# A change to a kernel

A Trainium2 kernel in raw Bass. Each change is traced through the code before it is run; then its result is given, and at the end why.

## The inputs

From the reference program:

~~~python
D_MODEL = 1024
BATCH = 1
SEQ = 512
DEPTH = 1
GDN_HEADS = 8
GDN_DK = 128
GDN_DV = 128
GDN_CONV = 4
GDN_CHUNK = 64
DSA_HEADS = 8
DSA_KV_HEADS = 2
DSA_DH = 128
IDX_HEADS = 8
IDX_DIM = 64
TOPK_MAX = 256
Q_BLOCK = 128
D_FF = 2816
FFN_CONV = 3
EPS = 1e-6
GDN_QK_W = GDN_HEADS * GDN_DK
GDN_V_W = GDN_HEADS * GDN_DV
GDN_CONV_CH = 2 * GDN_QK_W + GDN_V_W
DSA_Q_W = DSA_HEADS * DSA_DH
DSA_KV_W = DSA_KV_HEADS * DSA_DH
IDX_Q_W = IDX_HEADS * IDX_DIM
IN_SPLITS = (GDN_CONV_CH, GDN_V_W, GDN_HEADS, GDN_HEADS,
             DSA_Q_W, DSA_KV_W, DSA_KV_W, IDX_Q_W, IDX_DIM, IDX_HEADS,
             D_MODEL, D_MODEL)
N_IN = GDN_CONV_CH + GDN_V_W + 2 * GDN_HEADS + DSA_Q_W + 2 * DSA_KV_W + IDX_Q_W + IDX_DIM + IDX_HEADS + 2 * D_MODEL
DEPTH_2 = 2
N_A = DEPTH_2 // 2
N_B = DEPTH_2 - N_A
RMS_EPS = 1e-6
FOX_HEADS = 16
FOX_HEAD_DIM = D_MODEL // FOX_HEADS
FOX_WIDTH = FOX_HEADS * FOX_HEAD_DIM
MLA_HEADS = 16
MLA_NOPE = 64
MLA_ROPE = 32
MLA_V = 64
def setup_inputs(seed=0):
    out = dict(first_inputs(seed))
    for name, value in second_inputs(seed + 1).items():
        if name != "x":
            out[name + "_2"] = value
    return out
def setup_inputs(seed=0):
    import zlib
    import numpy as np
    out = dict(_drawn_inputs(seed))
    spreads = {}
    factors = {'gdn_norm_g': 6.115,
     'idx_k_norm_g': 5.148,
     'branch_gate_b': 8.0,
     'norm2_g': 3.099,
     'ffn_conv_b': 2.92,
     'attn_norm_2': 4.992,
     'ffn_norm_2': 2.843,
     'kv_norm_2': 8.0,
     'ckv_norm_2': 8.0,
     'cq_norm_2': 8.0,
     'final_norm_2': 2.79}
    for name, (base, spread) in spreads.items():
        noise = np.random.default_rng([zlib.crc32(name.encode()), seed]).standard_normal(out[name].shape)
        drawn = base * np.exp(spread * noise) if base else spread * noise
        out[name] = __import__('jax').numpy.asarray(drawn.astype(out[name].dtype))
    for name, factor in factors.items():
        out[name] = (out[name] * factor).astype(out[name].dtype)
    return out
~~~

## The kernel

This version passes the check below. Parts that the changes do not touch are left out, as marked.

~~~python
from contextlib import ExitStack
import numpy as np
import concourse.bass as bass
from concourse import mybir
F32 = mybir.dt.float32
F32R = mybir.dt.float32r
BF16 = mybir.dt.bfloat16
I32 = mybir.dt.int32
ACT = mybir.ActivationFunctionType
ALU = mybir.AluOpType
AX = mybir.AxisListType.X
P = 128
# ... lines 13 to 19 left out
GH = 8
# ... lines 21 to 29 left out
SEGS = [("misc", 1, 8), ("gk", 8, 8), ("gq", 8, 8), ("gv", 8, 8), ("zga", 16, 8),
# ... lines 31 to 36 left out
BASE, KT, CNT = {}, {}, {}
_n = 0
for _name, _c, _k in SEGS:
    BASE[_name], CNT[_name], KT[_name] = _n, _c, _k
    _n += _c
PANELS = _n
KT_OF = [k for _, c, k in SEGS for _ in range(c)]
# ... lines 44 to 55 left out
NORMS = {"norm1": (8, "x", True), "ikn": (0, "h", True), "norm2": (8, "x", True), "final1": (0, "h", True),
# ... lines 57 to 65 left out
XR, YR, YH, SQ, NROW, NTMP, NHI = {}, {}, {}, {}, {}, {}, {}
# ... lines 67 to 86 left out
def build(nc, I, out):
    with ExitStack() as ctx:
        def sb(name, shape, dt=F32):
            return ctx.enter_context(nc.sbuf_tensor("b_" + name, shape, dt))
        def sem(name):
            return ctx.enter_context(nc.semaphore(name))
# ... lines 93 to 116 left out
        pb = [ctx.enter_context(nc.psum_tensor(f"bank{i}", [P, T], F32)) for i in range(8)]
# ... lines 118 to 126 left out
        def V(name, c=0, rows=slice(0, P)):
            if isinstance(c, int):
                return vec[rows, VO[name] + c:VO[name] + c + 1]
            return vec[rows, bass.ds(c + VO[name], 1)]
# ... lines 131 to 150 left out
        w_hi, w_lo, mm_done, out_free = sem("panel_hi"), sem("panel_lo"), sem("products_done"), sem("bank_read")
# ... lines 152 to 158 left out
        def wait(eng, s, v, base=0):
            if isinstance(v, int) and v <= 0:
                return
            eng.wait_ge(s, v + base if base else v)
# ... lines 163 to 170 left out
        def load(sp, seg, after=None):
            kt, base = KT[seg], BASE[seg]
            def step(n, t, q, r):
# ... lines 174 to 179 left out
        def split_hi(act, n, half, par, kt):
            act.wait_ge(w_raw[par], (half + 1) * 16)
            cols = slice(0, kt * P)
            if n in PARTED:
                act.wait_ge(p_mm, PARTED.index(n) + 1)
                act.activation(wh[:, par, 0:CUT * P], raw[:, par, 0:CUT * P], ACT.Copy).then_inc(p_hi, 1)
                cols = slice(CUT * P, kt * P)
            wait(act, mm_done, n - 1)
            act.activation(wh[:, par, cols], raw[:, par, cols], ACT.Copy).then_inc(w_hi, 1)
        def split_lo(dve, n, half, par, kt):
            dve.wait_ge(w_hi, n + 1)
            cols = slice(CUT * P if n in PARTED else 0, kt * P)
            dve.tensor_tensor(wl[:, par, cols], raw[:, par, cols], wh[:, par, cols].bitcast(F32),
                              ALU.subtract).then_inc(w_lo, 1)
# ... lines 194 to 207 left out
        def split_and(eng, split, seg, post, post_first=False):
            base = BASE[seg]
            def step(n, t, q, r):
                par = (base + r) % 2
                if split is split_lo and n + 2 in PARTED:
                    split_part_lo(eng, n + 2)
                if post is not None and post_first:
                    post(n, t, q, r, pb[par])
                if not isinstance(n, int):
                    split(eng, n + 2, q + ((base + r) // 2 + 1), par, KT[seg])
                elif n + 2 < PANELS:
                    split(eng, n + 2, (n + 2) // 2, par, KT_OF[n + 2])
                if post is not None and not post_first:
                    post(n, t, q, r, pb[par])
            each_panel(eng, seg, step)
        def products(pe, seg, hi, lo, tile0=0, ready=None, between=None, first=0):
            kt, base = KT[seg], BASE[seg]
            def step(n, t, q, r):
# ... lines 226 to 246 left out
        def split_first(eng, split, seg, post):
            def step(n, t, q, r):
# ... lines 249 to 252 left out
        def products_first(pe, seg, hi, lo, tile0=0, ready=None):
            def step(n, t, q, r):
# ... lines 255 to 259 left out
        def slice_k(pe, n, par, k, kt, hi, lo, tile0, free=None):
# ... lines 261 to 300 left out
        def norm_pool(pool, name):
# ... lines 302 to 305 left out
            if dst != "h":
                hi, lo, rdy = (xh, xl, x_ready) if dst == "x" else (yh, yl, y_ready)
# ... lines 308 to 333 left out
        def norm_act(act, name):
            cnt, dst, own = NORMS[name]
            hi = xh if dst == "x" else yh
# ... lines 337 to 340 left out
        def late_place(name):
            hi, lo, rdy, base = (xh, xl, x_ready, XR) if NORMS[name][1] == "x" else (yh, yl, y_ready, YR)
            return hi, lo, rdy, base[name], 2 if name == "cqn" else 0
        def late_hi(act, name, t, src, gain=None):
            hi, _, _, _, t0 = late_place(name)
            act.activation(tile_of(hi, t + t0 if t0 else t), src, ACT.Copy, scale=V(gain or name, t)).then_inc(n_hi, 1)
        def late_lo(dve, name, t, src, gain=None):
            hi, lo, rdy, base, t0 = late_place(name)
# ... lines 349 to 417 left out
        ra_, rb2 = row2[:, 0:NB], row2[:, NB:2 * NB]
# ... lines 419 to 430 left out
        def hidden_dve(dve, l, ch, norm=None):
            first, _ = PAIRS[ch]
            side = {0: 0, 1: FT}
            def post(n, t, q, r, bank):
# ... lines 435 to 442 left out
                scaled = raws[r] if l == "c" else dst
# ... lines 444 to 535 left out
        def conv_load(sp, seg):
            def step(n, t, q, r):
# ... lines 538 to 632 left out
        def conv_act(act):
            for m in range(ZGA + ALONE):
# ... lines 635 to 647 left out
                if 3 <= m < 27:
                    c, hd, bank = m - 3, (m - 3) % 8, pb[2 + (m - 3) % 2]
                    act.wait_ge(g_tr, c + 1)
                    if c < 16:
                        for b in range(NB):
                            at = GH * b + hd
                            last = act.activation(junk[c % 2][:, B(b)], bank[:, B(b)], ACT.Square,
                                                  accum_out=ss[:, c // 8, at:at + 1])
# ... lines 656 to 714 left out
        def conv_dve(dve):
            for m in range(ZGA + ALONE):
# ... lines 717 to 762 left out
                if m in (11, 19):
                    dve.wait_ge(g_rh, 1 + (m == 19))
                    at = 2 * (m == 19)
# ... lines 766 to 945 left out
        def gdn_dve(dve):
# ... lines 947 to 949 left out
            for i in range(GITER):
# ... lines 951 to 953 left out
                for lv, l in enumerate(LV):
                    for s in range(2):
# ... lines 956 to 958 left out
                        dve.tensor_tensor(odd, odd, packed(b[1][:, 0:256], l), ALU.subtract).then_inc(g_tu, 1)
                    if lv == 0 and three:
                        gate(PAIR0[i])
                for c in range(NB):
                    for s in range(2):
                        hd, b = 2 * i + s, gbanks(s)
                        if c > 0:
# ... lines 966 to 968 left out
                            dve.tensor_tensor(uu[s][:, B(c)], uu[s][:, B(c)], b[0][:, 0:P], ALU.add).then_inc(g_vn, 1)
                    for s in range(2):
# ... lines 971 to 976 left out
                        else:
                            dve.wait_ge(g_S, i * 6 + (2 * (c - 1) + s + 1))
                            dve.scalar_tensor_tensor(out=state[:, s, :], in0=state[:, s, :], scalar=dl[:, c, hd:hd + 1],
                                                     in1=b[1][:, 0:P], op0=ALU.mult, op1=ALU.add).then_inc(g_S, 1)
# ... lines 981 to 999 left out
        i_mean, i_key, i_sq, i_s, i_r, i_acc, i_cs, i_qh, i_z, i_kh, i_kl = (
            sem("idx_" + n) for n in "mean key_steps squares dots relu summed causal q_hi zeros k_hi k_lo".split())
        SCORES = [(i, 2 * j + s) for j in range(4) for s in range(2) for i in (3, 2, 1)]
        IDX = BASE["idx"]
        DKV, DQS, GB = BASE["dkv"], BASE["dqs"], BASE["gb"]
        vraw = [take((17 + g) * T, T) for g in range(2)]
        vD = operands("dsa_v", arena_at + 4 * 23 * T, 2, NB, 2 * P)
        pTd = operands("dsa_pT", arena_at + 4 * 27 * T, 2, 1280)
# ... lines 1008 to 1015 stand in the diff
        COL = {3: 0, 2: 1, 0: 2, 1: 3}
        GROUPS = [(3,), (2, 0), (1,)]
        TURNED = ((pb[5][:, :], 0, 512), (pb[6][:, :], 512, 512), (pb[4][:, 256:512], 1024, 256))
        def spot(i):
            return {3: pb[2][:, 0:512], 2: pb[3][:, 0:384], 0: pb[3][:, 384:512], 1: pb[4][:, 0:256]}[i]
        def projected(p):
            return DS[:, 16, :] if p == 0 else DS[:, 8 + p - 5, :] if p < 9 else DS[:, p - 9, :]
        def index_pe(pe):
            def dot(u):
                i, hh = SCORES[u]
                wait(pe, i_r, u - 2)
                s_, j, half, nk = pb[2 + u % 3][:, 0:(i + 1) * P], hh // 2, hh % 2, (i + 1) * P
                pe.matmul(s_, iqh[:, j, B(i)], ikh[:, half, 0:nk], start=True, stop=False)
                pe.matmul(s_, iqh[:, j, B(i)], ikl[:, half, 0:nk], start=False, stop=False)
                pe.matmul(s_, iql[:, j, B(i)], ikh[:, half, 0:nk], start=False, stop=True).then_inc(i_s, 1)
            for p in range(17):
# ... lines 1032 to 1051 left out
                if p == 11:
                    for g in range(2):
# ... lines 1054 to 1056 left out
                        m.then_inc(d_vt, 1)
        def index_act(act):
            for p in range(17):
# ... lines 1060 to 1063 left out
                if p == 3:
                    act.wait_ge(i_key, 2)
                    act.wait_ge(i_z, 2)
                    for half in range(2):
                        rows = slice(64 * half, 64 * half + 64)
                        act.activation(ikh[rows, half, :], ikn[rows, :], ACT.Copy).then_inc(i_kh, 1)
                if 4 <= p < 7:
                    for u in range(8 * (p - 4), 8 * (p - 4) + 8):
                        act.wait_ge(i_s, u + 1)
                        wait(act, i_acc, u - 2)
                        nk = (SCORES[u][0] + 1) * P
                        act.activation(rl[:, u % 3, 0:nk], pb[2 + u % 3][:, 0:nk], ACT.Relu).then_inc(i_r, 1)
# ... lines 1076 to 1111 left out
        def index_dve(dve):
            for p in range(7):
# ... lines 1114 to 1130 left out
                if p >= 4:
                    for u in range(8 * (p - 4), 8 * (p - 4) + 8):
                        i, hh = SCORES[u]
                        dve.wait_ge(i_r, u + 1)
                        nk, w = (i + 1) * P, mT[:, i, 2, hh:hh + 1]
# ... lines 1136 to 1165 left out
        DFILL, DDONE = {}, {}
# ... lines 1167 to 1177 left out
        def dsa_pe(pe):
            def panel_slices(some):
                for t, k in some:
                    n = GB + t
                    if t < 8:
                        slice_k(pe, n, n % 2, k, 8, xh, xl, 0)
                    else:
                        pe.wait_ge(y_ready, YR["gb"] + k + 1)
                        slice_k(pe, n, n % 2, k, 8, yh, yl, 0)
            def dots(h_):
                for j, group in enumerate(GROUPS):
                    wait(pe, d_m, 3 * h_ - 2 + j)
                    for i in group:
                        m = pe.matmul(spot(i), DS[:, h_, B(i)], DS[:, 8 + h_ // 4, 0:(i + 1) * P], start=True, stop=True)
                    m.then_inc(d_s, 1)
            def turn(h_, t):
                p = dsa_p[h_ % 2]
                if t == 0:
                    pe.wait_ge(d_n, h_ + 1)
                    wait(pe, d_tl, 3 * h_)
# ... lines 1198 to 1203 left out
                if t == 2:
                    if h_ + 1 < 8:
                        pe.wait_ge(d_m, 3 * h_ + 6)
                    for i in range(2, 4):
                        m = pe.transpose(pb[4][:, B(i)], p[:, POFF[i] + 2 * P:POFF[i] + 3 * P], ident)
                m.then_inc(d_pt, 1)
            def values(h_, j):
                c0, n = (0, 512, 1024, 896)[j], T - j * P
                if j == 0:
                    wait(pe, d_y, h_)
                    pe.wait_ge(d_vl, 2)
                pe.wait_ge(d_tl, 3 * h_ + (0, 1, 2, 1)[j] + 1)
# ... lines 1216 to 1219 left out
                if j == 2:
                    m.then_inc(d_o, 1)
            pe.wait_ge(out_free, DQS + 8)
            pe.wait_ge(i_r, len(SCORES))
            for h_ in range(-1, 8):
# ... lines 1225 to 1230 left out
                panel_slices(DFILL[h_][1])
                if h_ >= 0:
                    turn(h_, 2)
                panel_slices(DFILL[h_][2])
# ... lines 1235 to 1237 left out
                panel_slices(DFILL[h_][3])
                if h_ >= 0:
                    values(h_, 2)
            panel_slices(DTAIL)
        def gb_gate(act, t):
            act.wait_ge(mm_done, GB + t + 1)
            if t == 0:
                act.wait_ge(i_key, 3)
# ... lines 1246 to 1265 stand in the diff
                    act.dma_start(h[:, h_ - 1, :], I["x"][h_ - 1]).then_inc(s_xt[h_ - 1], 16)
                if h_ in DDONE:
                    t = DDONE[h_]
                    split_hi(act, GB + t + 2, (GB + t + 2) // 2, (GB + t) % 2, 8)
# ... lines 1270 to 1276 stand in the diff
                    dve.wait_ge(out_free, GB + t + 1)
# ... lines 1278 to 1284 stand in the diff
                            wait(dve, d_pt, 3 * h_)
                        for i in group:
                            nk = (i + 1) * P
# ... lines 1288 to 1319 stand in the diff
                    pool.tensor_tensor(yl[:, t, :], sgb[t], yh[:, t, :].bitcast(F32), ALU.subtract).then_inc(y_ready, 1)
        frow, frow2, frow3 = (take((24 + j) * T, T) for j in range(3))
        dec_hi, dec_lo = operands("fox_decay_hi", arena_at + 4 * 27 * T, T), operands("fox_decay_lo", arena_at + 4 * 28 * T, T)
        QA, KA = operands("fox_qa", arena_at + 4 * 24 * T, 3, T), operands("fox_ka", arena_at + 4 * 27 * T, 3, T)
        QB = operands("fox_qb", arena_at + 4 * 3 * T, 3, T)
# ... lines 1325 to 1362 stand in the diff
        cs, rt = take(20480, T), take(20992, T)
        ang, kf, ri32 = take(8192, T), take(8704, T), take(9216, T).bitcast(I32)
        posi = take(9728, T).bitcast(I32)
        h_s, h_m, h_e, h_n, h_t, h_th, h_tl, h_o, h_y = d_s, d_m, d_e, d_n, d_pt, d_th, d_tl, d_o, d_y
        h_hot, h_b, h_f = (sem("heads_" + n) for n in "one_hot lower_half y_lo".split())
        v_mm, v_hi, v_lo = sem("v_products"), sem("v_hi"), sem("v_lo")
        k_mm, k_ev, k_ea = sem("k_products"), sem("k_copied_dve"), sem("k_copied_act")
        c_n, c_hi, c_lo = sem("ckv_normed"), sem("ckv_hi"), sem("ckv_lo")
        hm, hs, hr = (take(21504 + 8 * j, 2, 4) for j in range(3))
        causal = mats[:, MO["zero0"]:MO["zero0"] + NB, :].rearrange("p a b -> p (a b)")
        class Heads:
            def __init__(self, name, first, scale, q, k, v, p, hi, lo, y, tmp, kt, operand, nxt):
                self.name, self.first, self.scale = name, first, scale
                self.q, self.k, self.v, self.p, self.hi, self.lo, self.y, self.tmp = q, k, v, p, hi, lo, y, tmp
                self.kt, self.operand, self.nxt = kt, operand, nxt
                thirds = [0, (kt + 2) // 3, kt - kt // 4 if kt == 8 else 4, kt]
                self.fill = {}
                for h_ in range(-1, 13):
# ... lines 1381 to 1387 stand in the diff
                if h_ >= 16:
                    return BASE[self.nxt] + h_ - 16
                return BASE["uqb"] + h_ - 1 if self.name == "mla" else BASE["fqk"] + h_
        HALF = [slice(0, 64), slice(64, 128)]
        vF_ = operands("fox_v", arena_at + 4 * 8 * T, NB, 16, P)
        pTf = operands("fox_pT", arena_at + 4 * 35 * T, 2, 1280)
        fox_p = [take(30 * T + 1280 * r, 1280) for r in range(2)]
        FOX = Heads("fox", 8, 0.125, None, None, vF_, fox_p,
# ... lines 1396 to 1402 left out
        MLA = Heads("mla", 24, 96.0 ** -0.5, qM3, lambda h_: kM[:, h_, :], vM_, mla_p,
                    [xh[:, 0, :], xh[:, 1, :], pT2[:, 0, :]], [xl[:, 0, :], xl[:, 1, :], pT2[:, 1, :]],
                    [ssq[:, :], rrow[:, :]], take(41 * T, T), 6, (xh, xl, 2), "mo")
        def heads_pe(pe, A):
            def panel_slices(some):
                for hp, k in some:
                    n = A.panel(hp)
                    if hp < 16:
                        slice_k(pe, n, n % 2, k, A.kt, *A.operand)
                    else:
                        pe.wait_ge(h_f, A.first // 2 + k - 3)
                        slice_k(pe, n, n % 2, k, 8, yh, yl, 0)
            def dots(h_):
                g = A.first + h_
# ... lines 1417 to 1425 stand in the diff
                        s_, nk = spot(i), slice(0, (i + 1) * P)
                        if A.name == "fox":
                            pe.matmul(s_, QA[:, h_ % 3, B(i)], KA[:, h_ % 3, nk], start=True, stop=False)
                            m = pe.matmul(s_, QB[:, h_ % 3, B(i)], KB_[h_ % 3][:, nk], start=False, stop=True)
                        else:
                            m = pe.matmul(s_, A.q[h_ % 3][:, B(i)], A.k(h_)[:, nk], start=True, stop=True)
                    m.then_inc(h_s, 1)
            def turn(h_, t):
                g, p = A.first + h_, A.p[h_ % 2]
                if t == 0:
                    pe.wait_ge(h_n, g + 1)
                    wait(pe, h_tl, 3 * g)
                    for i in range(4):
                        m = pe.transpose(pb[5][:, B(i)], p[:, POFF[i]:POFF[i] + P], ident)
                if t == 1:
                    for i in range(1, 4):
                        m = pe.transpose(pb[6][:, B(i - 1)], p[:, POFF[i] + P:POFF[i] + 2 * P], ident)
                    m = pe.transpose(pb[6][:, B(3)], p[:, POFF[3] + 3 * P:POFF[3] + 4 * P], ident)
                if t == 2:
                    pe.wait_ge(h_tl, 3 * g + 1)
# ... lines 1446 to 1448 left out
            def values(h_, j):
                g, t, c0 = A.first + h_, (0, 1, 2, 1)[j], (0, 0, 0, 384)[j]
                if j == 0:
                    wait(pe, h_y, g)
                pe.wait_ge(h_tl, 3 * g + t + 1)
                n, v = T - j * P, A.v[:, j, h_, :]
                pe.matmul(pb[7][:, j * P:T], v, A.hi[t][:, c0:c0 + n], start=(j == 0), stop=False)
                m = pe.matmul(pb[7][:, j * P:T], v, A.lo[t][:, c0:c0 + n], start=False, stop=(j == 2))
                if j == 2:
                    m.then_inc(h_o, 1)
            for h_ in range(-1, 16):
                if h_ + 1 < 16:
                    dots(h_ + 1)
                panel_slices(A.fill[h_][0])
# ... lines 1463 to 1465 left out
                panel_slices(A.fill[h_][1])
                if h_ >= 0:
                    turn(h_, 2)
                    for j in (0, 1, 3):
                        values(h_, j)
# ... lines 1471 to 1477 stand in the diff
            if h_ >= 3:
# ... lines 1479 to 1493 stand in the diff
        def heads_act(act, A):
            for h_ in range(-1, 17):
                g = A.first + h_
                p, c = A.p[(h_ + 1) % 2], (h_ + 1) % 2
                def exps(j):
                    act.wait_ge(h_m, 3 * (g + 1) + j + 1)
                    for i in GROUPS[j]:
                        at, col = p[:, POFF[i]:POFF[i] + (i + 1) * P], slice(COL[i], COL[i] + 1)
                        m = act.activation(at, at, ACT.Exp, bias=hm[:, c, col], scale=-1.0, accum_out=hs[:, c, col])
                    m.then_inc(h_e, 1)
                def turned(t):
                    bank, w = ((5, 512), (6, 512), (5, 256))[t]
                    act.wait_ge(h_t, 3 * g + t + 1)
                    act.activation(A.hi[t][:, 0:w], pb[bank][:, 0:w], ACT.Copy).then_inc(h_th, 1)
                if h_ >= 1:
# ... lines 1509 to 1528 stand in the diff
                    act.wait_ge(h_y, g)
                    act.activation(yh[:, h_ // 2 - 1, :], A.y[(h_ // 2 - 1) % 2], ACT.Copy).then_inc(yh_done, 1)
        def project(dve, A, h_):
            n = A.panel(h_)
            bank = pb[n % 2]
            dve.wait_ge(mm_done, n + 1)
            if A.name == "mla":
                if h_ >= 3:
# ... lines 1537 to 1551 stand in the diff
                        dve.wait_ge(h_s, 3 * (g + 1) + j + 1)
                        if j == 0:
                            wait(dve, h_t, 3 * g)
                        for i in group:
# ... lines 1556 to 1583 stand in the diff
            pool.drain()
            pool.tensor_copy(QB[HI64, h_ % 3, :], mats[HI64, MO["hot"], h_:h_ + 1].broadcast_to([64, T])).then_inc(h_hot, 1)
            pool.drain()
        def fox_zeros(pool):
            pool.wait_ge(n_ms, NROW["final1"] + 2)
            pool.drain()
            for r in range(3):
                pool.tensor_scalar(KB_[r].rearrange("p (c t) -> p c t", t=P), rep(ident, NB), 0.0, None, ALU.mult).then_inc(i_z, 1)
            pool.drain()
        def heads_pool(pool, A):
# ... lines 1594 to 1600 stand in the diff
                    project_pool(pool, h_ + 2)
                if h_ + 4 < 18:
                    n = A.panel(h_ + 4)
                    pool.wait_ge(w_lo, n)
                    split_lo(pool, n, n // 2, n % 2, KT_OF[n])
                if A.name == "fox" and 0 <= h_ and h_ + 3 < 16:
                    one_hot(pool, h_ + 3)
                if h_ >= 2 and h_ % 2 == 0:
                    t = h_ // 2 - 1
                    pool.wait_ge(yh_done, YH[{"fox": "foxo", "mla": "mlao"}[A.name]] + t + 1)
                    pool.tensor_tensor(yl[:, t, :], A.y[t % 2], yh[:, t, :].bitcast(F32), ALU.subtract).then_inc(h_f, 1)
        def token_products(pe, n, x, first, last, banks, freed=None, ready=None):
            pe.wait_ge(w_lo, n + 1)
# ... lines 1614 to 1632 left out
        def v_hi_act(act, A, n, half, banks, col=None):
            if A.name == "fox":
                act.wait_ge(n_dg, NROW["final1"] + 1)
            for b in range(NB):
                if b < NB - 1:
                    act.wait_ge(v_mm, V_BEFORE[A.name] + 3 * half + b + 1)
                else:
                    act.wait_ge(mm_done, n + 1)
                act.activation(v_tile(A, b, half, 0), by_head(pb[banks[b]][:, :]), ACT.Copy,
                               scale=1.0 if col is None else col[:, b:b + 1]).then_inc(v_hi, 1)
        def v_lo_dve(dve, A, n, half, banks, col=None):
            for b in range(NB):
                dve.wait_ge(v_hi, VH_BEFORE[A.name] + 4 * half + b + 1)
                hi, lo, src = v_tile(A, b, half, 0).bitcast(F32), v_tile(A, b, half, 1), by_head(pb[banks[b]][:, :])
# ... lines 1647 to 1651 left out
                m.then_inc(out_free if A.name == "fox" or b == NB - 1 else v_lo, 1)
        V_BEFORE, VH_BEFORE = {"fox": 0, "mla": 6}, {"fox": 0, "mla": 8}
        VB, VB0 = [2, 3, 4, 5], [4, 5, 2, 3]
# ... lines 1655 to 1660 left out
        r_ang, r_cs, r_kr, r_k0, r_kall = (
            sem("mla_" + n) for n in "angles sines k_rope k_rope0 k_rope_all".split())
        LO, HI64 = slice(0, 64), slice(64, 128)
# ... lines 1664 to 1697 left out
        def _(pool):
# ... lines 1699 to 1713 left out
            for t in range(8):
                m = SQ["c2dn"] + 2 * t
                for k, total in ((0, ssq[:, :]), (1, ssq2)):
# ... lines 1717 to 1720 left out
                    else:
                        pool.wait_ge(ssq_done, m + k - 1)
                        pool.tensor_tensor(total, total, sqb[:, k, :], ALU.add).then_inc(ssq_done, 1)
# ... lines 1724 to 1741 left out
            for q in range(1, 16):
                pool.tensor_copy(kM[HI64, q, :], kM[HI64, 0, :]).then_inc(r_kall, 1)
# ... lines 1744 to 1752 left out
        def _(act):
# ... lines 1754 to 1760 left out
            act.activation(identb[:, :], ident, ACT.Copy).then_inc(s_maskb, 1)
            act.activation(maskTb[:, :], M("maskT"), ACT.Copy).then_inc(s_maskb, 1)
            act.activation(selR[0:8, :, :], ident[0:8, 0:8].unsqueeze(2).broadcast_to([8, GH, P]), ACT.Copy).then_inc(g_sel, 1)
# ... lines 1764 to 1767 left out
            for t in range(GBF):
                split_hi(act, GB + t + 2, (GB + t + 2) // 2, (GB + t) % 2, 8)
                gb_gate(act, t)
            dsa_act(act)
            split_and(act, split_hi, "wout", square_h(act, "wout", "norm2"))
            act.wait_ge(s_gain, 1)
            for ch in range(3):
                hidden_act(act, "c", ch)
                split_and(act, split_hi, f"c{ch}dn",
# ... lines 1777 to 1786 stand in the diff
            act.dma_start(posi, I["pos"].broadcast_to([P, T])).then_inc(s_pos, 16)
            for ch in range(3):
                hidden_act(act, "s", ch)
                split_and(act, split_hi, f"s{ch}dn", square_h(act, "s2dn", "kvn") if ch == 2 else None)
                if ch == 0:
                    act.wait_ge(r_ang, 1)
                    act.activation(cs, ang, ACT.Sin).then_inc(r_cs, 1)
            def kva_post(n, t, q, r, bank):
                if t < 2:
                    act.wait_ge(mm_done, BASE["kva"])
                    for k in range(4 * t, 4 * t + 4):
                        late_hi(act, "an1", k, h[:, k, :])
            split_and(act, split_hi, "kva", kva_post)
            act.wait_ge(out_free, BASE["kva"] + 3)
            act.wait_ge(mm_done, BASE["kva"] + 3)
# ... lines 1802 to 1804 left out
            act.activation(kM[HI64, 0, :], pb[2][HI64, :], ACT.Copy).then_inc(r_k0, 1)
            def dq_post(n, t, q, r, bank):
                if t == 4:
                    for k in range(2):
                        act.wait_ge(c_n, k + 1)
                        act.activation(xh[:, k, :], ckr[:, k, :], ACT.Copy).then_inc(c_hi, 1)
# ... lines 1811 to 1814 left out
            def uk_post(n, t, q, r, bank):
                for o in range(NB):
                    k_tile_wait(act, n, t, o)
                    act.activation(kM[LO, 8 * t + 2 * o, :], pb[KB[t][o]][LO, :], ACT.Copy).then_inc(k_ea, 1)
# ... lines 1819 to 1828 left out
        def _(dve):
            for t in range(DT):
# ... lines 1831 to 1833 left out
                else:
                    dve.wait_ge(first_sum, t)
                    dve.tensor_tensor(ssq[:, :], ssq[:, :], kF[:, t, :], ALU.add).then_inc(first_sum, 1)
# ... lines 1837 to 1840 left out
            for t in range(DT + 1):
# ... lines 1842 to 1846 left out
                if t >= 1:
                    dve.wait_ge(n_hi, t)
                    dve.tensor_tensor(xl[:, t - 1, :], tmpb[:, (t - 1) % 2, :], xh[:, t - 1, :].bitcast(F32),
                                      ALU.subtract).then_inc(x_ready, 1)
# ... lines 1851 to 1865 left out
            dve.tensor_scalar(ra_, pb[7][:, 0:NB], 1.0 / D, EPS, ALU.mult, ALU.add).then_inc(n_ev, 1)
# ... lines 1867 to 1871 left out
            dve.tensor_scalar(rb2, rb2, 1.0 / D, EPS, ALU.mult, ALU.add).then_inc(n_ev, 1)
# ... lines 1873 to 1875 left out
            dve.tensor_tensor(blk(diag[:, :]), rep(ident, NB), bc(rb2, P), ALU.mult).then_inc(n_dg, 1)
            def final_h(t):
                dve.scalar_tensor_tensor(out=tile_of(h, t), in0=tile_of(h, t), scalar=V("final1", t),
                                         in1=pb[7][:, :], op0=ALU.mult, op1=ALU.mult)
            def fv0_post(n, t, q, r, bank):
# ... lines 1881 to 1886 left out
                    final_h(t - 2)
                if t == 3:
                    v_lo_dve(dve, FOX, n, 0, VB, rb2)
            split_and(dve, split_lo, "fv0", fv0_post)
            def ff_post(n, t, q, r, bank):
# ... lines 1892 to 1899 stand in the diff
                if t == 3:
                    v_lo_dve(dve, FOX, n, 1, VB, rb2)
            split_and(dve, split_lo, "fv1", fv1_post)
# ... lines 1903 to 1908 stand in the diff
            for ch in range(3):
                hidden_dve(dve, "s", ch, "fn0" if ch == 0 else None)
                split_and(dve, split_lo, f"s{ch}dn", add_to_h(dve, "kvn") if ch == 2 else add_to_h(dve), True)
                if ch == 0:
                    rope_dve(dve)
# ... lines 1914 to 2120 left out
        for ch, (first, cnt) in enumerate(PAIRS):
# ... lines 2122 to 2179 left out
~~~

## The check

Each version is built for the chip and then run in the instruction-level simulator with its race detector on. The run must end, and the outputs must be finite and agree with the reference within bounds. A version can fail by a data race, a semaphore race, a deadlock, NaN or inf, wrong values, a read of memory that it has not written, or a refusal by the build. The simulator fills memory that was never written with NaN and refuses most reads of bytes that still belong to an earlier tile.

## Change 1, to the kernel above

~~~diff
--- before.py
+++ after.py
@@ -1008,8 +1008,8 @@
         sgb = [take((12 + j) * T, T) for j in range(5)] + [take((39 + j) * T, T) for j in range(3)]
         dsa_p = [take(34 * T + 1280 * r, 1280) for r in range(2)]
         dm, ds_, dr = (take(21664 + 8 * j, 2, 4) for j in range(3))
-        d_vt, d_vr, d_vh, d_vl, d_s, d_m, d_e, d_r, d_n, d_pt, d_th, d_tl, d_o, d_y = (
-            sem("att_" + n) for n in "v_turned v_raw v_hi v_lo logits maxima exps reciprocals normalised turned turned_hi "
+        d_vt, d_vr, d_vh, d_vl, d_s, d_m, d_e, d_n, d_pt, d_th, d_tl, d_o, d_y = (
+            sem("att_" + n) for n in "v_turned v_raw v_hi v_lo logits maxima exps normalised turned turned_hi "
             "turned_lo out gated".split())
         DSCALE = 128.0 ** -0.5
         POFF = {3: 0, 2: 512, 0: 896, 1: 1024}
@@ -1246,20 +1246,28 @@
             act.activation(sgb[t], pb[(GB + t) % 2][:, :], ACT.Tanh, bias=V("gbb", t), scale=0.5).then_inc(out_free, 1)
         def dsa_act(act):
             for h_ in range(-1, 9):
+                p, c = dsa_p[(h_ + 1) % 2], (h_ + 1) % 2
+                def exps(j):
+                    act.wait_ge(d_m, 3 * h_ + 4 + j)
+                    for i in GROUPS[j]:
+                        at, col_ = p[:, POFF[i]:POFF[i] + (i + 1) * P], slice(COL[i], COL[i] + 1)
+                        m = act.activation(at, at, ACT.Exp, bias=dm[:, c, col_], scale=-1.0, accum_out=ds_[:, c, col_])
+                    m.then_inc(d_e, 1)
+                def turned(t):
+                    bank, c0, w = TURNED[t]
+                    act.wait_ge(d_pt, 3 * h_ + t + 1)
+                    act.activation(pTd[:, 0, c0:c0 + w], bank, ACT.Copy).then_inc(d_th, 1)
                 if h_ + 1 < 8:
-                    p, c = dsa_p[(h_ + 1) % 2], (h_ + 1) % 2
-                    for j, group in enumerate(GROUPS):
-                        act.wait_ge(d_m, 3 * h_ + 4 + j)
-                        for i in group:
-                            nk, col_ = (i + 1) * P, slice(COL[i], COL[i] + 1)
-                            at = p[:, POFF[i]:POFF[i] + nk]
-                            m = act.activation(at, at, ACT.Exp, bias=dm[:, c, col_], scale=-1.0, accum_out=ds_[:, c, col_])
-                        m.then_inc(d_e, 1)
+                    exps(0)
                 if 0 <= h_ < 8:
                     wait(act, d_o, h_)
-                    for t, (bank, c0, w) in enumerate(TURNED):
-                        act.wait_ge(d_pt, 3 * h_ + t + 1)
-                        act.activation(pTd[:, 0, c0:c0 + w], bank, ACT.Copy).then_inc(d_th, 1)
+                    turned(0)
+                    turned(1)
+                if h_ + 1 < 8:
+                    exps(1)
+                    exps(2)
+                if 0 <= h_ < 8:
+                    turned(2)
                 if h_ >= 1:
                     act.wait_ge(gate_mul, h_)
                     act.activation(yh[:, h_ - 1, :], sgb[h_ - 1], ACT.Copy).then_inc(yh_done, 1)
@@ -1270,7 +1278,12 @@
                     gb_gate(act, t)
         def dsa_dve(dve):
             for h_ in range(-1, 9):
-                c = (h_ + 1) % 2
+                p, c = dsa_p[(h_ + 1) % 2], (h_ + 1) % 2
+                def low(t):
+                    bank, c0, w = TURNED[t]
+                    dve.wait_ge(d_th, 3 * h_ + t + 1)
+                    dve.tensor_tensor(pTd[:, 1, c0:c0 + w], bank, pTd[:, 0, c0:c0 + w].bitcast(F32), ALU.subtract)\
+                        .then_inc(d_tl, 1)
                 if h_ >= 1:
                     t = h_ - 1
                     dve.wait_ge(d_o, h_)
@@ -1278,7 +1291,6 @@
                     dve.scalar_tensor_tensor(out=sgb[t], in0=sgb[t], scalar=1.0, in1=pb[7][:, :], op0=ALU.add, op1=ALU.mult)\
                         .then_inc(d_y, 1)
                 if h_ + 1 < 8:
-                    p = dsa_p[c]
                     for j, group in enumerate(GROUPS):
                         dve.wait_ge(d_s, 3 * h_ + 4 + j)
                         if j == 0:
@@ -1288,32 +1300,30 @@
                             m = dve.tensor_tensor_reduce(p[:, POFF[i]:POFF[i] + nk], spot(i), mask[:, i, 0:nk], -DSCALE, -FILL,
                                                          ALU.add, ALU.min, dm[:, c, COL[i]:COL[i] + 1])
                         m.then_inc(d_m, 1)
-                for t, (bank, c0, w) in enumerate(TURNED):
-                    if 0 <= h_ < 8:
-                        dve.wait_ge(d_th, 3 * h_ + t + 1)
-                        dve.tensor_tensor(pTd[:, 1, c0:c0 + w], bank, pTd[:, 0, c0:c0 + w].bitcast(F32), ALU.subtract)\
-                            .then_inc(d_tl, 1)
-                    if t == 0 and h_ + 1 < 8:
-                        dve.wait_ge(d_e, 3 * h_ + 6)
-                        wait(dve, d_n, h_)
-                        dve.reciprocal(dr[:, c, :], ds_[:, c, :]).then_inc(d_r, 1)
+                if 0 <= h_ < 8:
+                    low(0)
+                    low(1)
                 if h_ >= 1:
                     t = h_ - 1
                     dve.wait_ge(d_y, h_)
                     dve.scalar_tensor_tensor(out=sgb[t], in0=sgb[t], scalar=0.5, in1=h[:, t, :], op0=ALU.mult, op1=ALU.add)\
                         .then_inc(gate_mul, 1)
-                if h_ in DDONE:
-                    n = GB + DDONE[h_] + 2
-                    dve.wait_ge(w_lo, n)
-                    split_lo(dve, n, n // 2, n % 2, 8)
+                if 0 <= h_ < 8:
+                    low(2)
+                if h_ + 1 < 8:
+                    dve.wait_ge(d_e, 3 * h_ + 6)
+                    dve.reciprocal(dr[:, c, :], ds_[:, c, :])
+                    dve.drain()
+                    for i in (3, 2, 0, 1):
+                        at = p[:, POFF[i]:POFF[i] + (i + 1) * P]
+                        m = dve.tensor_scalar(at, at, dr[:, c, COL[i]:COL[i] + 1], None, ALU.mult)
+                    m.then_inc(d_n, 1)
         def dsa_pool(pool):
             for h_ in range(0, 10):
-                if h_ < 8:
-                    pool.wait_ge(d_r, h_ + 1)
-                    for i in (3, 2, 0, 1):
-                        p = dsa_p[h_ % 2][:, POFF[i]:POFF[i] + (i + 1) * P]
-                        m = pool.tensor_scalar(p, p, dr[:, h_ % 2, COL[i]:COL[i] + 1], None, ALU.mult)
-                    m.then_inc(d_n, 1)
+                if h_ - 1 in DDONE:
+                    n = GB + DDONE[h_ - 1] + 2
+                    pool.wait_ge(w_lo, n)
+                    split_lo(pool, n, n // 2, n % 2, 8)
                 if h_ >= 2:
                     t = h_ - 2
                     pool.wait_ge(yh_done, t + 1)
@@ -1325,38 +1335,46 @@
         KB_ = [operands(f"fox_kb{r}", arena_at + 4 * T * at, T) for r, at in enumerate((6, 40, 41))]
         qk = ssq[:, :]
         h_qk, h_ql, h_kb = (sem("fox_" + n) for n in "qk_hi q_lo kb".split())
-        f_1, f_2 = sem("decay_a"), sem("decay_b")
+        f_1, f_2, f_3 = sem("decay_a"), sem("decay_b"), sem("decay_rows")
         R16 = slice(0, 16)
-        def decay_act(act):
-            act.wait_ge(f_1, 1)
-            act.activation(frow2[R16, :], frow[R16, :], ACT.Abs)
-            act.drain()
-            act.activation(frow2[R16, :], frow2[R16, :], ACT.Exp, scale=-1.0).then_inc(f_2, 1)
-            act.wait_ge(f_1, 2)
-            act.activation(frow2[R16, :], frow2[R16, :], ACT.Ln).then_inc(f_2, 1)
-        def decay_dve(dve):
-            dve.wait_ge(out_free, BASE["ff"] + 1)
-            dve.tensor_scalar(frow[R16, :], frow[R16, :], V("foxb", 0, R16), None, ALU.add).then_inc(f_1, 1)
-            dve.memset(frow3[R16, :], 1.0)
-            dve.wait_ge(f_2, 1)
-            dve.tensor_scalar(frow2[R16, :], frow2[R16, :], 1.0, None, ALU.add).then_inc(f_1, 1)
-            dve.tensor_scalar(frow[R16, :], frow[R16, :], 0.0, None, ALU.min)
-            dve.wait_ge(f_2, 2)
-            dve.drain()
-            dve.tensor_tensor(frow2[R16, :], frow[R16, :], frow2[R16, :], ALU.subtract)
-            dve.drain()
-            dve.tensor_tensor_scan(frow[R16, :], frow3[R16, :], frow2[R16, :], 0.0, ALU.mult, ALU.add)
-            dve.drain()
-            dve.tensor_scalar(dec_hi[R16, :], frow[R16, :], -8.0, None, ALU.mult)
-            dve.drain()
-            dve.scalar_tensor_tensor(out=dec_lo[R16, :], in0=frow[R16, :], scalar=-8.0, in1=dec_hi[R16, :].bitcast(F32),
-                                     op0=ALU.mult, op1=ALU.subtract)
-            dve.drain()
-            dve.wait_ge(i_z, 5)
+        def decay_act(act, step):
+            if step == 0:
+                act.wait_ge(f_1, 1)
+                act.activation(frow2[R16, :], frow[R16, :], ACT.Abs)
+                act.drain()
+                act.activation(frow2[R16, :], frow2[R16, :], ACT.Exp, scale=-1.0).then_inc(f_2, 1)
+            if step == 1:
+                act.wait_ge(f_1, 2)
+                act.activation(frow2[R16, :], frow2[R16, :], ACT.Ln).then_inc(f_2, 1)
+        def decay_dve(dve, step):
+            if step == 0:
+                dve.wait_ge(out_free, BASE["ff"] + 1)
+                dve.tensor_scalar(frow[R16, :], frow[R16, :], V("foxb", 0, R16), None, ALU.add).then_inc(f_1, 1)
+                dve.memset(frow3[R16, :], 1.0)
+            if step == 1:
+                dve.wait_ge(f_2, 1)
+                dve.tensor_scalar(frow2[R16, :], frow2[R16, :], 1.0, None, ALU.add).then_inc(f_1, 1)
+                dve.tensor_scalar(frow[R16, :], frow[R16, :], 0.0, None, ALU.min)
+            if step == 2:
+                dve.wait_ge(f_2, 2)
+                dve.tensor_tensor(frow2[R16, :], frow[R16, :], frow2[R16, :], ALU.subtract)
+                dve.drain()
+                dve.tensor_tensor_scan(frow[R16, :], frow3[R16, :], frow2[R16, :], 0.0, ALU.mult, ALU.add)
+                dve.drain()
+                dve.tensor_scalar(dec_hi[R16, :], frow[R16, :], -8.0, None, ALU.mult)
+                dve.drain()
+                dve.scalar_tensor_tensor(out=dec_lo[R16, :], in0=frow[R16, :], scalar=-8.0, in1=dec_hi[R16, :].bitcast(F32),
+                                         op0=ALU.mult, op1=ALU.subtract).then_inc(f_1, 1)
+        def decay_pool(pool):
+            pool.wait_ge(f_1, 3)
+            pool.wait_ge(i_z, 5)
             for r in range(3):
-                dve.tensor_copy(KB_[r][64:80, :], dec_hi[R16, :])
-                m = dve.tensor_copy(KB_[r][96:112, :], dec_lo[R16, :])
-            m.then_inc(f_1, 1)
+                pool.drain()
+                pool.tensor_copy(KB_[r][64:80, :], dec_hi[R16, :])
+                pool.drain()
+                m = pool.tensor_copy(KB_[r][96:112, :], dec_lo[R16, :])
+            m.then_inc(f_3, 1)
+            pool.drain()
         kM = take(0, 16, T)
         cqr, ckr = take(8192, 6, T), take(16384, 2, T)
         rck = take(17408, T)
@@ -1381,7 +1399,7 @@
                     self.fill[h_] = [[(h_ + 3, k_) for k_ in range(a, b)] for a, b in zip(thirds, thirds[1:])]
                 self.fill[13] = [[(16, 0)], [(16, 1), (16, 2)], [(16, 3)]]
                 self.fill[14] = [[(16, 4)], [(16, 5)], [(17, 0)]]
-                self.fill[15] = [[], [(17, 1)], [(17, 2)]]
+                self.fill[15] = [[(17, 1)], [(17, 2)], [(17, 3)]]
             def panel(self, h_):
                 if self.name == "mla" and h_ == 0:
                     return BASE["uqa"]
@@ -1417,9 +1435,9 @@
                 pe.wait_ge(out_free, (BASE["uv1"] if A.name == "mla" and h_ == 0 else A.panel(h_)) + 1)
                 if A.name == "fox":
                     pe.wait_ge(h_hot, h_ + 1)
-                    pe.wait_ge(h_qk, 3 * h_ + 3)
+                    pe.wait_ge(h_qk, 2 * h_ + 2)
                     pe.wait_ge(h_ql, h_ + 1)
-                    pe.wait_ge(h_kb, 2 * h_ + 2)
+                    pe.wait_ge(h_kb, 3 * h_ + 3)
                 for j, group in enumerate(GROUPS):
                     wait(pe, h_m, 3 * g - 2 + j)
                     for i in group:
@@ -1471,7 +1489,7 @@
                 panel_slices(A.fill[h_][2])
                 if h_ >= 0:
                     values(h_, 2)
-            panel_slices([(17, 3), (17, 4), (17, 5), (16, 6), (17, 6), (16, 7), (17, 7)])
+            panel_slices([(17, 4), (17, 5), (16, 6), (17, 6), (16, 7), (17, 7)])
         def project_act(act, h_):
             c = h_ % 3
             act.wait_ge(out_free, FOX.panel(h_) + 1)
@@ -1479,15 +1497,16 @@
                 act.wait_ge(h_s, 3 * (FOX.first + h_) - 6)
             act.activation(QA[LO, c, :], qk[LO, :], ACT.Copy).then_inc(h_qk, 1)
             act.activation(KA[HI64, c, :], qk[HI64, :], ACT.Copy).then_inc(h_qk, 1)
-            act.activation(KA[LO, c, :], qk[HI64, :], ACT.Copy).then_inc(h_qk, 1)
         def project_dve(dve, h_):
-            dve.wait_ge(h_qk, 3 * h_ + 1)
+            dve.wait_ge(h_qk, 2 * h_ + 1)
             dve.tensor_tensor(QA[HI64, h_ % 3, :], qk[LO, :], QA[LO, h_ % 3, :].bitcast(F32), ALU.subtract).then_inc(h_ql, 1)
         def project_pool(pool, h_):
             c = h_ % 3
             pool.drain()
-            pool.wait_ge(h_qk, 3 * h_ + 3)
+            pool.wait_ge(h_qk, 2 * h_ + 2)
             pool.tensor_tensor(KB_[c][LO, :], qk[HI64, :], KA[HI64, c, :].bitcast(F32), ALU.subtract).then_inc(h_kb, 1)
+            pool.drain()
+            pool.tensor_copy(KA[LO, c, :], KA[HI64, c, :]).then_inc(h_kb, 1)
             pool.drain()
             pool.tensor_copy(QB[LO, c, :], QA[LO, c, :]).then_inc(h_kb, 1)
             pool.drain()
@@ -1509,20 +1528,27 @@
                     act.wait_ge(h_o, g)
                     wait(act, h_y, g - 1)
                     act.activation(A.tmp[HALF[0], :], pb[7][HALF[1], :], ACT.Copy).then_inc(h_b, 1)
-                if A.name == "fox" and h_ + 2 < 16:
+                early = A.name == "fox" and h_ + 2 < 16
+                if early:
                     project_act(act, h_ + 2)
-                if h_ + 4 < 18:
-                    n = A.panel(h_ + 4)
-                    split_hi(act, n, n // 2, n % 2, KT_OF[n])
-                if h_ + 1 < 16:
+                    exps(0)
+                    exps(1)
+                elif h_ + 1 < 16:
+                    if h_ + 4 < 18:
+                        n = A.panel(h_ + 4)
+                        split_hi(act, n, n // 2, n % 2, KT_OF[n])
                     exps(0)
                 if 0 <= h_ < 16:
                     wait(act, h_o, g)
                     turned(0)
                     turned(1)
                 if h_ + 1 < 16:
-                    exps(1)
+                    if not early:
+                        exps(1)
                     exps(2)
+                if early and h_ + 4 < 18:
+                    n = A.panel(h_ + 4)
+                    split_hi(act, n, n // 2, n % 2, KT_OF[n])
                 if 0 <= h_ < 16:
                     turned(2)
                 if h_ >= 2 and h_ % 2 == 0:
@@ -1537,15 +1563,34 @@
                     dve.wait_ge(h_s, 3 * (A.first + h_) - 6)
                 dve.tensor_tensor(A.q[h_ % 3], bank[:, :], cs, ALU.mult).then_inc(out_free, 1)
             else:
-                wait(dve, h_qk, 3 * h_)
-                wait(dve, h_kb, 2 * h_)
+                wait(dve, h_qk, 2 * h_)
+                wait(dve, h_kb, 3 * h_)
                 wait(dve, h_ql, h_)
                 dve.tensor_tensor(qk, bank[:, :], rrow[:, :], ALU.mult).then_inc(out_free, 1)
         def heads_dve(dve, A):
             for h_ in range(-1, 17):
                 g, c = A.first + h_, (h_ + 1) % 2
                 p = A.p[c]
-                if h_ + 2 < 16:
+                def low(t):
+                    bank, w = ((5, 512), (6, 512), (5, 256))[t]
+                    dve.wait_ge(h_th, 3 * g + t + 1)
+                    dve.tensor_tensor(A.lo[t][:, 0:w], pb[bank][:, 0:w], A.hi[t][:, 0:w].bitcast(F32), ALU.subtract)\
+                        .then_inc(h_tl, 1)
+                def halves():
+                    p_, s = (h_ - 1) // 2, (h_ - 1) % 2
+                    dve.wait_ge(h_b, g - 8)
+                    if s == 0 and p_ >= 2:
+                        dve.wait_ge(h_f, A.first // 2 + p_ - 5)
+                    dve.tensor_tensor(A.y[p_ % 2][HALF[s], :], pb[7][HALF[0], :], A.tmp[HALF[0], :], ALU.add).then_inc(h_y, 1)
+                def scaled():
+                    dve.wait_ge(h_e, 3 * (g + 1) + 3)
+                    dve.reciprocal(hr[:, c, :], hs[:, c, :])
+                    dve.drain()
+                    for i in (3, 2, 0, 1):
+                        at = p[:, POFF[i]:POFF[i] + (i + 1) * P]
+                        m = dve.tensor_scalar(at, at, hr[:, c, COL[i]:COL[i] + 1], None, ALU.mult)
+                    m.then_inc(h_n, 1)
+                if A.name == "mla" and h_ + 2 < 16:
                     project(dve, A, h_ + 2)
                 for j, group in enumerate(GROUPS):
                     if h_ + 1 < 16:
@@ -1556,28 +1601,21 @@
                             m = dve.tensor_tensor_reduce(p[:, POFF[i]:POFF[i] + (i + 1) * P], spot(i), causal[:, (3 - i) * P:T],
                                                          -A.scale, -FILL, ALU.add, ALU.min, hm[:, c, COL[i]:COL[i] + 1])
                         m.then_inc(h_m, 1)
-                    if j == 0 and h_ >= 1:
-                        p_, s = (h_ - 1) // 2, (h_ - 1) % 2
-                        dve.wait_ge(h_b, g - 8)
-                        if s == 0 and p_ >= 2:
-                            dve.wait_ge(h_f, A.first // 2 + p_ - 5)
-                        dve.tensor_tensor(A.y[p_ % 2][HALF[s], :], pb[7][HALF[0], :], A.tmp[HALF[0], :], ALU.add)\
-                            .then_inc(h_y, 1)
+                    if j == (2 if A.name == "fox" else 0) and h_ >= 1:
+                        halves()
                 if A.name == "fox" and h_ + 2 < 16:
                     project_dve(dve, h_ + 2)
                 if 0 <= h_ < 16:
-                    for t, (bank, w) in enumerate(((5, 512), (6, 512), (5, 256))):
-                        dve.wait_ge(h_th, 3 * g + t + 1)
-                        dve.tensor_tensor(A.lo[t][:, 0:w], pb[bank][:, 0:w], A.hi[t][:, 0:w].bitcast(F32), ALU.subtract)\
-                            .then_inc(h_tl, 1)
+                    low(0)
+                    low(1)
+                    if A.name == "mla" or h_ >= 13:
+                        low(2)
                 if h_ + 1 < 16:
-                    dve.wait_ge(h_e, 3 * (g + 1) + 3)
-                    dve.reciprocal(hr[:, c, :], hs[:, c, :])
-                    dve.drain()
-                    for i in (3, 2, 0, 1):
-                        at = p[:, POFF[i]:POFF[i] + (i + 1) * P]
-                        m = dve.tensor_scalar(at, at, hr[:, c, COL[i]:COL[i] + 1], None, ALU.mult)
-                    m.then_inc(h_n, 1)
+                    scaled()
+                if 0 <= h_ < 13 and A.name == "fox":
+                    low(2)
+                if A.name == "fox" and h_ + 3 < 16:
+                    project(dve, A, h_ + 3)
         def one_hot(pool, h_):
             if h_ >= 3:
                 pool.wait_ge(h_s, 3 * (FOX.first + h_) - 6)
@@ -1594,7 +1632,7 @@
             if A.name == "fox":
                 for h_ in range(3):
                     one_hot(pool, h_)
-                pool.wait_ge(f_1, 3)
+                decay_pool(pool)
                 project_pool(pool, 0)
             for h_ in range(-1, 17):
                 if A.name == "fox" and h_ + 2 < 16:
@@ -1777,10 +1815,15 @@
                           square_h(act, "c2dn", "an0", "an0f", "final1") if ch == 2 else None)
             split_and(act, split_hi, "fv0", lambda n, t, q, r, bank: v_hi_act(act, FOX, n, 0, VB, rb2) if t == 3 else None)
             split_and(act, split_hi, "ff", None)
-            decay_act(act)
-            split_and(act, split_hi, "fv1", lambda n, t, q, r, bank: v_hi_act(act, FOX, n, 1, VB, rb2) if t == 3 else None)
+            decay_act(act, 0)
+            def fv1_act(n, t, q, r, bank):
+                if t == 0:
+                    decay_act(act, 1)
+                if t == 3:
+                    v_hi_act(act, FOX, n, 1, VB, rb2)
+            split_and(act, split_hi, "fv1", fv1_act)
             split_hi(act, BASE["fqk"] + 2, BASE["fqk"] // 2 + 1, BASE["fqk"] % 2, 8)
-            act.wait_ge(f_1, 3)
+            act.wait_ge(f_3, 1)
             project_act(act, 0)
             heads_act(act, FOX)
             split_and(act, split_hi, "fo", square_h(act, "fo", "fn0"))
@@ -1892,8 +1935,10 @@
                 dve.wait_ge(mm_done, n + 1)
                 dve.tensor_tensor(frow, bank[:, :], rrow[:, :], ALU.mult).then_inc(out_free, 1)
             split_and(dve, split_lo, "ff", ff_post)
-            decay_dve(dve)
+            decay_dve(dve, 0)
             def fv1_post(n, t, q, r, bank):
+                if t < 2:
+                    decay_dve(dve, t + 1)
                 final_h(t + 2)
                 if t < 2:
                     final_h(6 + t)
@@ -1903,6 +1948,7 @@
             split_lo(dve, BASE["fqk"] + 2, BASE["fqk"] // 2 + 1, BASE["fqk"] % 2, 8)
             project(dve, FOX, 0)
             project_dve(dve, 0)
+            project(dve, FOX, 1)
             heads_dve(dve, FOX)
             split_and(dve, split_lo, "fo", add_to_h(dve, "fn0"), True)
             late_diag(dve, "fn0", D)
~~~

### Trace

1. The diff, in order.
- Semaphore `d_r` goes.
- `dsa_act`: the exps and the turned copies of adjoining heads interleave (`dsa_p`, `dm`, `ds_`, `pTd`, banks 4 to 6, `d_m`, `d_e`, `d_pt`, `d_th`).
- `dsa_dve` and `dsa_pool`: the scaling of `dsa_p` moves to VectorE, the `split_lo` of `DDONE` panels moves to GpSimd (`w_lo`).
- Decay: it splits into steps 0, 1 and 2, the copies into `KB_` go to `decay_pool` with the new `f_3`, and the `drain` after `wait_ge(f_2, 2)` goes.
- `fill[15]` gains one slice, and the tail loses it.
- `h_qk` drops to two increments per head and `h_kb` rises to three; `KA[LO]` is now written by GpSimd.
- `heads_act` and `heads_dve` are reordered; `project` runs three heads ahead for fox.
- `fv1` posts on both engines carry decay steps, and `project(dve, FOX, 1)` runs before `heads_dve`.

2. DSA progress. Can the new interleave close a cycle?
- At h_=-1, ScalarE does exps 0, 1, 2 for head 0. They wait `d_m` 1, 2, 3, which VectorE's first maxima supply. VectorE then waits `d_e` 3, scales, and `d_n` becomes 1.
- At h_=0, PE issues dots(1). Turn 0 waits `d_n` 1, and turn 2 waits `d_m` 6, which VectorE supplies before `low(0)`.
- ScalarE does exps(0) on `d_m` 4, turned 0 and 1, exps 1 and 2 on `d_m` 5 and 6, then turned(2) on `d_pt` 3. VectorE's `low(2)` waits `d_th` 3, and the scaling waits `d_e` 6.
- At h_=7 there are no exps and no scaling, and at h_=8 only the gating remains.
- Every wait points backwards, so there is no cycle.

3. DSA reuse.
- Exps for head 2 overwrite `ds_[:, 0]`, which the reciprocal of head 0 read. The wait on `d_m` 7 is met only by a VectorE instruction queued after that reciprocal, and a `drain` follows the reciprocal.
- `dm[:, 0]` is rewritten by head 2's maxima after VectorE waited `d_e` 3.
- `dr` is written and then drained before its use as a pointer scalar. The Trainium skill's VectorE page says a `[P,1]` statistic used by the next op is read stale without that; here the drain closes it.
- Bank 4: dots(h+2) come after `values(h, 2)`, whose wait is `d_tl` 3h+3. That closes the low read of columns 256:512.

4. `split_lo` on GpSimd uses only SBUF operands, `raw`, `wh` and `wl`, and `heads_pool` already runs it on GpSimd, so the engine is legal.
- Each waits `w_lo` n, so earlier increments are in.
- The handover back to VectorE at "wout" depends on `DDONE` and `DTAIL`, which are left out. It stays open and is not counted.

5. Decay across engines.
- VectorE step 0 increments `f_1` to 1. ScalarE step 0 does Abs, a drain and Exp, so `f_2` is 1.
- In fv1 at t=0, ScalarE issues its `split_hi` before waiting `f_1` 2, so VectorE's `split_lo` can proceed. VectorE step 1 then waits `f_2` 1 and raises `f_1` to 2. Ln raises `f_2` to 2.
- At t=1, step 2 waits `f_2` 2. After it `f_1` is 3 and GpSimd copies; `f_3` is 1 and ScalarE starts `project_act`.
- No deadlock.

6. Decay on VectorE itself. Which instruction writes `frow` last before the subtraction?
- Step 1 is `dve.tensor_scalar(frow2..., 1.0, ..., ALU.add).then_inc(f_1, 1)`, then `dve.tensor_scalar(frow[R16, :], frow[R16, :], 0.0, None, ALU.min)` with no increment.
- Step 2 is `dve.wait_ge(f_2, 2)`, then `dve.tensor_tensor(frow2[R16, :], frow[R16, :], frow2[R16, :], ALU.subtract)`.
- `f_2` reaches 2 through ScalarE's Ln, which waits `f_1` 2. That increment belongs to the add in front of the min, so the wait covers the add and not the min.
- The old text had `dve.drain()` exactly between this wait and the subtraction.

7. Does anything between them stand in for that drain?
- VectorE issues, after the min, `final_h(2)` and `final_h(6)`, with no increments in `final_h`. At t=1 comes `split_lo`, which waits `w_hi`, and then step 2.
- That `w_hi` is raised by ScalarE's `split_hi`, which waits a raw load and `mm_done` n-1. PE products for it rest on `w_lo` increments that VectorE issued before the min. The t=1 `split_lo` raises `w_lo`, yet no VectorE wait before step 2 consumes it.
- `split_part_lo` runs only if the panel is in `PARTED`, which is not printed; this is the one unseen line.
- The Trainium skill's VectorE page says in-order issue and the pipeline flush do not make a same-engine read after write safe. It also says one intervening op removed the staleness it measured. Three ops intervene here, so silicon would probably give right bytes, but that is an observation and no ordering edge.
- The kernel itself waits on its own semaphore across distance: `dve.wait_ge(d_y, h_)` precedes the second gating op with all maxima and lows between. A detector that asks for an edge finds none for `frow`.

8. The remaining decay pairs.
- `frow3` memset to the scan: the drain after the subtraction closes it.
- `dec_hi` is drained before `dec_lo`, and `f_1` 3 sits on the `dec_lo` op.
- `decay_pool` drains between copies. The final one carries `f_3`, on which ScalarE waits before it overwrites `QA` (slots 24 to 26, the `frow` rows).

9. Fox projection counts.
- `project(1)` waits `h_qk` 2, `h_kb` 3, `h_ql` 1. These come from `project_act(0)`, the three increments of `project_pool(0)` and `project_dve(0)`.
- At h_=-1 ScalarE runs `project_act(1)`, and VectorE ends with `project(2)`, fed by `fill[-1]` = panel 2. At h_=12 `project(15)` is the last.
- Dots of head h wait `h_kb` 3h+3, which covers `KA[LO]`. GpSimd's copy of `KA[HI64]` follows `h_qk` 2h+2.

10. Head order.
- At fox h_=5, VectorE does maxima for 6, halves on `h_b`, `project_dve(7)`, low 0 and 1, scaled, low 2, `project(8)`. PE needs `h_tl` for t=0,1 first, then t=2. Scaled waits only exps(2), which ScalarE issues before turned(2).
- `fill[5]` completes panel 8 before `values(5, 2)`, so `project(8)` is fed.
- `values(h, 0)` waits `h_y` g, supplied by halves, which depends on the previous `h_o`. No cycle.
- `fill[15]` slice (17,3) waits `h_f` 4 for fox, raised at GpSimd h_=8. It closes.

11. Weighing. Every count and cycle examined closes. What remains is the read of `frow` in step 2 after the min of step 1, with its drain removed and no semaphore path from min to read on any schedule. The forecast is a data race on `frow`; the doubt is whether the detector accepts the three intervening VectorE instructions as order.

Verdict before the run: it fails with a data race (chance of passing: 32 in 100).

### Result

The version failed with a data race.

~~~text
RaceCondition: Single-core race (core 0)
READ(b_arena) without proper synchronization with prior op WRITE(b_arena) which is DVE instruction #1015, but this READ is only synchronized with DVE instructions through #1014.
Prior Instruction I-6857 : DVE TensorScalarPtr out=[dt.float32@b_arena_set+12288:[[21888, 16], [1, 512]]] in=[dt.float32@b_arena_set+12288:[[21888, 16], [1, 512]], 0] op0=AluOpType.min reverse0=False op1=AluOpType.bypass reverse1=False apply_transpose=False is_tensor_scalar_addr=False is_scalar_tensor_tensor=False is_tensor_tensor_scan=False negate_second_output=False 
Current Instruction I-6863 : DVE TensorTensor wait:S[decay_b]>=2 out=[dt.float32@b_arena_set+12800:[[21888, 16], [1, 512]]] in=[dt.float32@b_arena_set+12288:[[21888, 16], [1, 512]], dt.float32@b_arena_set+12800:[[21888, 16], [1, 512]]] op=AluOpType.subtract 
~~~

## Trying a fix

Steps 6 and 7 found this fault. I-6857 (DVE #1015) is step 1's `min` on `frow`; I-6863 is step 2's subtraction, waiting `decay_b`, that is `f_2`, for 2. Its synchronisation reaches only #1014. A repair must order that unsignalled write before the read.

~~~diff
--- before.py
+++ after.py
@@ -1358,4 +1358,5 @@
             if step == 2:
                 dve.wait_ge(f_2, 2)
+                dve.drain()
                 dve.tensor_tensor(frow2[R16, :], frow[R16, :], frow2[R16, :], ALU.subtract)
                 dve.drain()
~~~

The drain makes VectorE finish the `min`, and the `memset` of `frow3`, before the subtraction reads `frow`. It changes no count and adds no wait on another engine, so it cannot close a cycle. The split decay steps and the moved copies stay. The remaining doubt is a second fault behind this one: the handover of `split_lo` between engines or the fox reordering rests partly on left-out lines. Chance of passing: 83 in 100.

The patched version passed the check.

The run confirms that restoring the drain lets the whole changed version pass (it was not run on a chip). The patch cures the fault: the `min` must finish before the subtraction reads `frow`. It gives up only the omission of that drain; VectorE now also finishes its other earlier work there, while the split decay steps and the moved copies stay. No left-out line was guessed at, and the checker reports no second fault.

## Why change 1 failed

The rule comes from the message: on VectorE a same-engine read after write needs a wait or a drain that covers the writer. The Trainium skill's VectorE page agrees that in-order issue does not make it safe. In the starting kernel the `min`, the wait and the subtraction stood in the same order, and the `dve.drain()` after the wait protected them.

On a chip (not run) harm is unlikely: `final_h(2)`, `final_h(6)` and the `split_lo` subtract lie between, and the VectorE page measured that one intervening op removed the staleness. That is a measurement, not a guarantee, so the objection is most likely the checker's alone.

The trace in hindsight. Steps 6 and 7 decided it.

Two side remarks in step 7 are false. It calls the condition on `PARTED` "the one unseen line", though `each_panel`, which runs the steps, and the body of `split_part_lo` are left out too. It also says the `d_y` wait comes "with all maxima and lows between"; of the lows only `low(0)` and `low(1)` stand between, and `low(2)` follows the second gating op.

The result settles step 11's doubt: the three intervening VectorE instructions did not count as order. It also settles that these left-out lines supplied no edge here. Step 4 left the "wout" handover open on `DDONE` and `DTAIL`; the patched version passed, so the checker has no objection there.

To carry over. When a change drops a VectorE drain, find for each read the last writer on that engine. Check that another drain stands between the two, or that a wait between them rests on an increment of that writer or of a later VectorE op, not only on one of an op before it.
